# A change to a kernel

A Trainium2 kernel in Tile. Each change is traced through the code before it is run; then its result is given, and at the end why.

## The inputs

From the reference program:

~~~python
D_MODEL = 1024
BATCH = 1
SEQ = 512
DEPTH = 2
HEAD_DIM = 64
N_HEADS = D_MODEL // HEAD_DIM
D_FF = 4 * D_MODEL
DECAY_LORA = 64
AAA_LORA = 64
GATE_LORA = 160
N_SHIFT_MIX = 6
BLOCK_Q = 128
N_A_LAYERS = DEPTH // 2
N_B_LAYERS = DEPTH - N_A_LAYERS
NORM_EPS = 1e-6
GN_EPS = 64e-5
DEPTH_2 = 1
M_HEADS = 4
M_HEAD_DIM = 128
M_WIDTH = M_HEADS * M_HEAD_DIM
M_CHUNK = 128
CONV_WIDTH = 4
N_HEADS_2 = 8
N_KV_GROUPS = 2
N_REP = N_HEADS_2 // N_KV_GROUPS
N_HEAD_DIM = 64
N_WIDTH = N_HEADS_2 * N_HEAD_DIM
N_KV_WIDTH = N_KV_GROUPS * N_HEAD_DIM
CMP_BLOCK = 32
CMP_STRIDE = 16
CMP_HIDDEN = 2 * N_HEAD_DIM
SEL_BLOCK = 64
SEL_TOPK = 16
WINDOW = 512
NSA_Q_BLOCK = 64
REL_BUCKETS = 32
REL_MAX_DIST = 1024
N_BRANCH = 2
BRANCH_WIDTH = 512
D_FF_2 = -(-8 * D_MODEL // (3 * 256)) * 256
RMS_EPS = 1e-6
BIG = 1e9
IN_SIZES = (M_WIDTH, M_WIDTH, M_WIDTH, M_WIDTH, M_HEADS, M_HEADS,
            N_WIDTH, 6 * N_KV_WIDTH, 3 * N_HEADS_2, N_BRANCH * D_MODEL)
D_IN_TOTAL = sum(IN_SIZES)
def setup_inputs(seed=0):
    out = dict(first_inputs(seed))
    for name, value in second_inputs(seed + 1).items():
        if name != "x":
            out[name + "_2"] = value
    return out
def setup_inputs(seed=0):
    import zlib
    import numpy as np
    out = dict(_drawn_inputs(seed))
    spreads = {}
    factors = {'rwkv_w1': 8.0,
     'rwkv_w2': 8.0,
     'rwkv_a0': 4.129,
     'rwkv_a1': 4.284,
     'rwkv_a2': 4.305,
     'rwkv_k_k': 4.366,
     'rwkv_k_a': 3.219,
     'rwkv_lnx_w': 3.779,
     'rwkv_lnx_b': 8.0,
     'kv_norm_g': 4.382,
     'k_norm_g': 7.987,
     'attn_norm_g': 8.0,
     'q_norm_g': 8.0,
     'g_norm_mix_2': 7.857,
     'b_in_2': 3.533,
     'g_mlstm_head_2': 33.513,
     'pe_cmp_2': 5.161,
     'g_norm_ffn_2': 13.249,
     'g_final_2': 22.945}
    for name, (base, spread) in spreads.items():
        noise = np.random.default_rng([zlib.crc32(name.encode()), seed]).standard_normal(out[name].shape)
        drawn = base * np.exp(spread * noise) if base else spread * noise
        out[name] = __import__('jax').numpy.asarray(drawn.astype(out[name].dtype))
    for name, factor in factors.items():
        out[name] = (out[name] * factor).astype(out[name].dtype)
    return out
~~~

## The kernel

This version passes the check below. Parts that the changes do not touch are left out, as marked.

~~~python
from contextlib import ExitStack
import numpy as np
import concourse.bass as bass
import concourse.tile as tile
from concourse import mybir
F32 = mybir.dt.float32
F32R = mybir.dt.float32r
I32 = mybir.dt.int32
AF = mybir.ActivationFunctionType
OP = mybir.AluOpType
AX = mybir.AxisListType
PSUM = bass.MemoryType.PSUM
T, D, KT = 512, 1024, 8
# ... lines 14 to 18 left out
def _constants():
# ... lines 20 to 32 left out
    at = 0
    for name, a in parts.items():
        CONST[name] = (at, a.shape[1])
        at += a.shape[1]
    return np.concatenate(list(parts.values()), 1).astype(np.float32)
PV = {}
# ... lines 39 to 50 left out
def _vectors(i):
    cols, at = [], 0
    def put(name, v):
        nonlocal at
        c = v.reshape(-1, 128).T
        PV[name] = (at, c.shape[1])
        at += c.shape[1]
        cols.append(c)
# ... lines 59 to 69 left out
    b = np.split(i["b_in_2"][0], IN_AT[:-1])
# ... lines 71 to 83 left out
    return np.ascontiguousarray(np.concatenate(cols, 1))
def _cols(w, width=128, rows=128):
    k, m = w.shape
    return w.reshape(k // rows, rows, m // width, width).transpose(2, 1, 0, 3).reshape(m // width, rows, k // rows * width)
def _rows(w, n=512):
    k, m = w.shape
    e = 1024 // n
    return w.reshape(k // 128 // e, e, 128, m // n, n).transpose(3, 0, 2, 1, 4).reshape(-1, 128, 1024)
def _halves(w):
    return np.concatenate([_cols(h).reshape(4, 2, 128, 512).transpose(0, 2, 1, 3).reshape(4, 128, 1024)
                           for h in np.split(w, 2)])
def _layout(i):
# ... lines 96 to 102 left out
    g1 = i["rwkv_g1"][0]
    a["g1"] = np.concatenate([_cols(g1[:, :128]), _cols(g1[:, 128:], 32)], 2)[0]
# ... lines 105 to 108 left out
    for j in range(2):
        a[f"mlp_in{j}"] = _cols(i["mlp_w_in"][j])
        a[f"mlp_out{j}"] = np.concatenate([_cols(g) for g in np.split(i["mlp_w_out"][j], 4)])
# ... lines 112 to 117 left out
    w = np.split(i["w_in_2"][0], IN_AT[:-1], axis=1)
# ... lines 119 to 128 left out
    b = np.split(i["b_in_2"][0], IN_AT[:-1])
# ... lines 130 to 142 left out
class Core:
# ... lines 144 to 147 left out
    def pool(self, name, bufs=1, st=None, **k):
        return (st or self.st).enter_context(self.tc.tile_pool(name=name, bufs=bufs, **k))
    def setup(self):
# ... lines 151 to 153 left out
        self.wst = self.pool("wst", 3)
# ... lines 155 to 158 left out
        self.vec = self.const.tile(list(self.ins["vec"].shape), F32, name="vec")
        self.cst = self.const.tile(list(self.ins["cst"].shape), F32, name="cst")
    def c(self, name):
        at, n = CONST[name]
        return self.cst[:, at:at + n]
    def v(self, name, k):
        at, _ = PV[name]
        return self.vec[:, at + k:at + k + 1]
    def t(self, name, shape=None, dt=F32):
        return self.tmp.tile(shape or [128, T], dt, name=name, tag="t")
    def chunk(self, src, rows=128, cols=1024, pool=None, low=None):
        nc = self.nc
        w = self.wst.tile([128, 1024], F32, name="w")
        h, l = ((pool or self.wsp).tile([128, cols if pool else 1024], F32R, name=n) for n in ("wh", "wl"))
        w, h, l = (z[:rows, :cols] for z in (w, h, l))
        nc.sync.dma_start(out=w, in_=src)
        nc.scalar.activation(h, w, AF.Copy)
        n = cols // 2
        for eng, s in zip(low or (nc.vector, nc.gpsimd), (slice(0, n), slice(n, cols))):
            eng.tensor_tensor(l[:, s], w[:, s], h[:, s].bitcast(F32), op=OP.subtract)
        return h, l
    def split(self, h, l, src, eng=None):
        nc = self.nc
        nc.scalar.activation(h, src, AF.Copy)
        (eng or nc.vector).tensor_tensor(l, src, h.bitcast(F32), op=OP.subtract)
# ... lines 184 to 195 left out
    def fms(self, ws, xs, m=128):
        ps = [self.mm.tile([128, T], F32, name="p") for _ in ws]
        n = len(xs)
        for k, x in enumerate(xs):
            s = slice(k * m, (k + 1) * m)
            for p, w in zip(ps, ws):
                self.mul3(p[:m], (w[0][:, s], w[1][:, s]), x, k == 0, k == n - 1)
        return [p[:m] for p in ps]
    def rsqrt(self, y, x, w):
# ... lines 205 to 207 left out
        for _ in range(3):
# ... lines 209 to 211 left out
    def rms(self, pool, parts, col, row=None, n=T, adds=None):
        nc = self.nc
        acc, last = self.t("acc")[:, :n], None
        for k, x in enumerate(parts):
            if k == 0:
                nc.scalar.activation(acc, x, AF.Square)
            else:
                s = self.t("sq")[:, :n]
                nc.scalar.activation(s, x, AF.Square)
                if adds and k == KT - 1:
                    last = s
                else:
                    (adds or nc.vector).tensor_tensor(acc, acc, s, op=OP.add)
# ... lines 225 to 227 left out
        at = [(i, x) for x in (acc, last) if x is not None for i in range(n)]
# ... lines 229 to 248 left out
    def rwkv(self):
# ... lines 250 to 252 left out
        R = self.pool("rw", st=st)
# ... lines 254 to 258 left out
        gh = R.tile([128, 2, T], F32R, name="gh")
        gl = R.tile([128, 2, T], F32R, name="gl")
        sr = ExitStack()
        R2 = self.pool("rw2", st=sr)
        AR = R2.tile([128, 8, 8, 2, 64], F32, name="AR")
# ... lines 264 to 268 left out
        XH = X.tile([128, KT, T], F32R, name="XH")
        XL = X.tile([128, KT, T], F32R, name="XL")
# ... lines 271 to 274 left out
        ps = ExitStack()
        sm = self.pool("sm", 4, st=ps, space=PSUM)
        land = [AR[:, k].rearrange("p a b c -> p (a b c)")[:, :T] for k in range(KT)]
        xT = ins["xT"].rearrange("(k p) t -> k p t", p=128)
        wa = self.wst.tile([128, 1024], F32, name="w")
# ... lines 280 to 288 left out
        by = W0.tile([128, 2, 8, 2], F32, name="by")
        at = PV["rwkv_norm_g"][0]
# ... lines 291 to 298 left out
        at = PV["w0"][0]
        half = self.vec[:, at:at + 16]
        nc.gpsimd.tensor_scalar(half, half, 0.5, None, op0=OP.mult)
        at = PV["k_a"][0]
# ... lines 303 to 312 left out
        def wa_split(j):
            for e in range(2):
                wa_parts[j, e] = [W0.tile([128, 512], F32R, name=n, bufs=4) for n in ("wah", "wal")]
                self.split(*wa_parts[j, e], wa_x[j, e])
        inner = [sm.tile([128, T], F32, name="s") for _ in range(2)]
        hh = RV.tile([128, KT, T], F32R, name="hh", tag="V")
        def inner_term(k, eng=nc.gpsimd):
            h, l = hh[:, k], W0.tile([128, T], F32R, name="hl", bufs=7)
            self.split(h, l, land[k], eng)
# ... lines 322 to 334 left out
        E = mybir.EngineType
        order = tc.manual_schedule(engines={E.PE, E.Activation, E.DVE, E.Pool})
        order.__enter__()
# ... lines 338 to 344 left out
        cols = lambda n, at: ins["g1"][:, at:at + 8 * n]
        feed = [(ins[n][j], 1024) for n in ("wk", "wr") for j in range(8)]
        feed += [(cols(128, 0), 1024)] + [(ins["wv"][j], 1024) for j in range(8)] + [(ins["g2"][0:128], 1024)]
        feed = iter(feed)
        both = (nc.vector, nc.gpsimd)
        ahead, low = [], [both]
        def fetch(*_):
            w = ahead.pop() if ahead else None
            for src, n in feed:
                ahead.append(self.chunk(src, cols=n, low=low[0]))
                break
            return w
        low[0] = (nc.vector, nc.vector)
        fetch()
        low[0] = both
# ... lines 360 to 365 left out
        def outer_weight(x, name, j):
            w, x = self.wst.tile([128, 1024], F32, name="w"), x.rearrange("p a t -> p (a t)")
# ... lines 368 to 371 left out
            outer_w.append(x)
# ... lines 373 to 376 left out
        class Mix:
            def __init__(self, p, by=nc.scalar, low=both):
                self.p, self.by, self.low, self.a = p, by, low, {}
                self.less = mu[1] if p == 2 else om[:, p // 2]
            def scaled(self, k):
                if k >= KT:
                    return
                self.a[k] = a = Y.tile([128, T], F32, name="mixa", bufs=3)
                x, g = H[:, k, 1:T + 1], self.less[:, k:k + 1]
                if self.by is nc.scalar:
                    nc.scalar.activation(a, x, AF.Copy, scale=g)
                else:
                    nc.gpsimd.tensor_scalar(a, x, g, 0.0, op0=OP.mult, op1=OP.add)
            def added(self, k, eng=nc.vector):
                a, g = self.a[k], core.v("mu", self.p * 8 + k)
                if eng is nc.vector:
                    eng.scalar_tensor_tensor(a, H[:, k, 0:T], g, a, op0=OP.mult, op1=OP.add)
                else:
                    b = Y.tile([128, T], F32, name="mixa", bufs=3)
                    nc.scalar.activation(b, H[:, k, 0:T], AF.Copy, scale=g)
                    eng.tensor_tensor(a, a, b, op=OP.add)
            def split(self, k, between=lambda: None):
                a = self.a.pop(k)
                nc.scalar.activation(XH[:, k], a, AF.Copy)
                between()
                self.low[k % 2].tensor_tensor(XL[:, k], a, XH[:, k].bitcast(F32), op=OP.subtract)
        core = self
        def banks(n=4):
            return [self.mm.tile([128, T], F32, name="p") for _ in range(n)]
        def four(ps, head):
            at = [(k, m) for m in range(4) for k in range(2)] if head else [(k, m) for k in range(2) for m in range(4)]
            at += [(k, m) for k in range(2, 6) for m in range(4)] + [(k, m) for m in range(4) for k in range(6, 8)]
            for n, (k, m) in enumerate(at):
# ... lines 410 to 412 left out
                self.mul3(ps[m], (w[0][:, s], w[1][:, s]), xs[k], k == 0, k == KT - 1)
                yield
        def take(steps, n):
            for _ in range(n):
                next(steps, None)
        th_h, th_l = {}, []
        def outer_input(j):
            hs = slice(64 * j, 64 * j + 64)
            x = wa[hs]
            if j == 0:
                nc.scalar.activation(x, x, AF.Tanh)
                th_l.append(self.t("th_l", dt=F32R))
# ... lines 425 to 434 left out
        def weigh(m):
            E, R, L = AR[:, m, :, 0, :], AR[:, m, :, 1, :], self.t("L")
            K, B = KB[:, m, :, 0, :], KB[:, m, :, 1, :]
# ... lines 438 to 453 left out
            nc.vector.tensor_copy(E[:, :, 1:], R[:, :, :63])
# ... lines 455 to 471 left out
        def normed(m):
# ... lines 473 to 478 left out
            kk3, E, B = c64(V[:, m]), AR[:, m, :, 0, :], KB[:, m, :, 1, :]
            nc.vector.tensor_tensor(V[:, m], V[:, m], n, op=OP.mult)
            nc.gpsimd.tensor_tensor(B, B, kk3, op=OP.mult)
            nc.vector.tensor_tensor(E, E, kk3, op=OP.mult)
# ... lines 483 to 493 left out
        order.__exit__(None, None, None)
        order = tc.manual_schedule(engines={E.PE})
        order.__enter__()
        wa, u = self.t("wa"), self.t("u")
        x = Mix(2, low=(nc.vector, nc.vector))
        shift(0)
        shift(1)
        x.scaled(0)
        p4 = banks()
        dense = four(p4, False)
        for k in range(KT):
            x.scaled(k + 1)
            x.added(k)
            x.split(k, lambda: shift(k + 2))
            take(dense, 4 if k < 6 else 0)
            if k == 2:
# ... lines 510 to 515 left out
                KB = self.pool("rk", st=sk).tile([128, 8, 8, 2, 64], F32, name="KB")
                V = RV.tile([128, KT, T], F32, name="V")
                A3 = V.rearrange("p m (c t) -> p (m c) t", t=64)
            if k == 3:
                outer_weight(gh, "w2", 0)
            if k == 4:
                outer_weight(gl, "a2", 1)
# ... lines 523 to 529 left out
        for m, p in enumerate(p4):
            take(dense, 2)
# ... lines 532 to 536 left out
        dense = four(p4, True)
        x = Mix(0, by=nc.gpsimd)
        def mixes(*ks):
            for k in ks:
                x.added(k)
                x.split(k)
                x.scaled(k + 2)
        def plan(*slots):
            for n, f in slots:
                take(dense, n)
                f()
        plan((2, lambda: (squared(0), go(0))),
             (4, lambda: (squared(1), go(0, 1))),
             (3, lambda: (summed(0), squared(2), go(0, 1), x.scaled(0), x.scaled(1))),
             (4, lambda: (summed(1), squared(3), go(2), mixes(0))),
             (3, lambda: (summed(2), go(1, 2), mixes(1))),
             (4, lambda: (summed(3), go(1, 2, 3), mixes(2))),
             (2, lambda: (rooted(0), go(2, 3))),
             (2, lambda: (mixes(3, 4))))
        for m, p in enumerate(p4):
            take(dense, 2)
            keyed(4 + m, p)
            squared(4 + m)
            if m == 1:
                go(3)
            if m == 2:
                mixes(5)
            if m == 3:
                go(3)
        p4 = banks()
        dense = four(p4, True)
        plan((2, lambda: (mixes(6, 7), normed(0))),
             (3, lambda: (summed(4), normed(1), go(4))),
             (3, lambda: (summed(5), tril(0), go(4))),
             (2, lambda: (summed(6), normed(2), go(4, 5))),
             (2, lambda: (summed(7), tril(1), go(4, 5))),
             (3, lambda: (rooted(4), normed(3), go(5, 6))),
             (3, lambda: (go(5, 6, 7), tril(2))),
             (2, lambda: (tril(3), go(6, 7))),
             (4, lambda: (normed(4), go(6, 7))))
        for m, p in enumerate(p4):
            take(dense, 2)
            received(m, p)
            if m == 1:
                go(7)
            if m == 3:
                normed(5)
        p4 = banks()
        dense = four(p4, True)
        x = Mix(5)
        plan((1, lambda: normed(6)),
             (1, lambda: tril(4)),
             (1, lambda: normed(7)),
             (1, lambda: tril(5)),
             (1, lambda: tril(6)),
             (3, lambda: (tril(7), x.scaled(0), x.scaled(1))))
        N = self.xt.rearrange("p a b -> p (a b)").rearrange("p (t s) -> p t s", s=64)
        idn = self.c("ident")
        both_copy = (lambda out, x: nc.scalar.activation(out, x, AF.Copy), nc.vector.tensor_copy)
        def flip(src, dst, b):
            q = sm.tile([128, 4, 128], F32, name="s")
            for j in range(4):
                nc.tensor.transpose(q[:64, j], src(4 * b + j), idn)
            for o in range(2):
                both_copy[(b + o) % 2](dst(slice(o * 64, o * 64 + 64), slice(4 * b, 4 * b + 4)),
                                       q[:64, :, o * 64:o * 64 + 64])
        for b in range(16):
            flip(lambda t: A3[:, :, t], lambda o, t: N[o, t, :], b)
            if b % 3 == 2:
                take(dense, 1)
            if b == 8:
                mixes(0, 1)
        flat = self.xt.rearrange("p a b -> p (a b)")
        def blocks(t, n, c, m):
            return bass.AP(tensor=flat.tensor, offset=flat.offset + t * 64 + c,
                           ap=[list(flat.ap[0]), [32 * 65, 2], [64, n], [1, m]])
        def substitution():
            for s in range(1, 31):
                n = 31 - s
                w = sub[:, :2 * n * s].rearrange("p (x a b) -> p x a b", x=2, b=s)
                nc.vector.tensor_tensor(w, blocks(s + 1, n, s, 1).to_broadcast([128, 2, n, s]),
                                        blocks(s, 1, 0, s).to_broadcast([128, 2, n, s]), op=OP.mult)
# ... lines 619 to 655 stand in the diff
                p4 = p.rearrange("p (m o n) -> p m o n", o=2, n=64)
                for e in range(2):
                    for o in range(2):
                        dst = V4[o * 64:o * 64 + 64, 2 * i + e, 4 * cb:4 * cb + 4]
                        src = p4[e * 64:e * 64 + 64, :, o]
                        if o == e and cb:
                            nc.vector.tensor_copy(dst, src)
# ... lines 663 to 670 stand in the diff
        order.__exit__(None, None, None)
        order = tc.manual_schedule(engines={E.PE})
        order.__enter__()
        sy.close()
        su = ExitStack()
        UP = self.pool("ru", st=su)
        Ti = H.rearrange("p k t -> p (k t)")[:, :4096].rearrange("p (i t) -> p i t", t=64)
        U = UP.tile([128, 64, 32], F32, name="U")
        def flips():
            for b in range(8):
                flip(lambda x: N[:, :, x], lambda o, x: U[o, :, x].rearrange("p i t -> p t i"), b)
                yield
            for b in range(16):
                flip(lambda t: N[:, t, :], lambda o, t: Ti[o, :, t].rearrange("p i t -> p t i"), b)
                yield
        def first(b):
            q = sm.tile([128, 16, 32], F32, name="s")
            g = self.t("g", [128, 16, 32])
            for j in range(16):
                i = b * 16 + j
                for o in (0, 64):
                    lo = slice(o + 32, o + 64)
                    nc.tensor.matmul(q[o:o + 32, j], lhsT=U[lo, i], rhs=Ti[lo, i, 32:], start=True, stop=True)
            for e, o in enumerate((0, 64)):
                both_copy[e](g[o:o + 32], q[o:o + 32])
            return g
        def second(b, g):
            r = sm.tile([128, 16, 32], F32, name="s")
            for j in range(16):
                i = b * 16 + j
                for o in (0, 64):
                    hi = slice(o, o + 32)
                    nc.tensor.matmul(r[hi, j], lhsT=U[hi, i], rhs=g[hi, j], start=True, stop=True)
            for e, o in enumerate((0, 64)):
                both_copy[e](Ti[o:o + 32, b * 16:b * 16 + 16, 32:], r[o:o + 32])
        dense = values(1)
        w, gb = self.wst.tile([128, 1024], F32, name="w")[:96], self.wst.tile([128, 1024], F32R, name="w")[:96]
        nc.sync.dma_start(out=w, in_=ins["g2"][128:160].unsqueeze(0).to_broadcast([3, 32, 1024]))
        nc.scalar.activation(gb, w, AF.Copy)
        nc.gpsimd.tensor_tensor(gb[64:96], w[64:96], gb[64:96].bitcast(F32), op=OP.subtract)
        for n, _ in enumerate(flips()):
            if n % 2:
                next(dense)
        g = []
        for n, b in enumerate((0, 1, -1, 2, -2, 3, -3)):
            take(dense, 3)
            if b < 0:
                second(-1 - b, g[-1 - b])
            else:
                g.append(first(b))
        for _ in dense:
            pass
        sx.close()
        sc = ExitStack()
        C1 = self.pool("rc", st=sc, side="right")
        C2 = self.pool("rc2", 2, st=sc, side="right")
        lw_t = C1.tile([128, 8, 64], F32, name="lw_t")
        lb_t = C1.tile([128, 8, 64], F32, name="lb_t")
        nc.sync.dma_start(out=lw_t, in_=ins["lnx"][0])
        nc.sync.dma_start(out=lb_t, in_=ins["lnx"][1])
        G = self.xt
        ga = fetch()
        at = PV["r_k"][0]
        rk = self.vec[:, at:at + 8, None]
        halves = [(m, slice(o, o + 64)) for m in range(8) for o in (0, 64)]
        b8 = lambda a: a[:, :, None].to_broadcast([128, 8, 64])
        st8 = [128, 8, 64]
        half_of = (slice(0, 64), slice(64, 128))
        new = lambda: sm.tile(st8, F32, name="s")
        stack = [128, 8, 2, 64]
        def left(c, XA):
            x = C2.tile(st8, F32, name="x", bufs=1)
            for j in range(2):
                q = self.mm.tile([128, 4, 128], F32, name="q", tag="p")
                for m, s in halves[8 * j:8 * j + 8]:
                    nc.tensor.matmul(q[s, m - 4 * j], lhsT=KB[s, m, c, 0],
                                     rhs=AR[s, m, c].rearrange("p a t -> p (a t)"), start=True, stop=True)
                ms = slice(4 * j, 4 * j + 4)
                mask = self.c("both")[:, None, :].to_broadcast([128, 4, 128])
                nc.vector.tensor_tensor(x[:, ms], q[:, :, :64], mask[:, :, :64], op=OP.mult)
# ... lines 751 to 768 left out
        def gate(c):
            p = self.mm.tile([128, T], F32, name="p")
            s = slice(c * 128, c * 128 + 128)
            self.mul3(p, (ga[0][:, s], ga[1][:, s]), (gh[:, 0], gl[:, 0]), True, False)
            nc.tensor.matmul(p, lhsT=gb[:, s], rhs=gh[:96, 1], start=False, stop=True)
# ... lines 774 to 819 left out
        def gated(m, eng, cs):
            z, ts = self.t("z"), slice(cs.start * 64, cs.stop * 64)
            nc.vector.tensor_tensor(c64(z)[:, cs], V4[:, cs, m], c64(G[:, m])[:, cs], op=OP.mult)
            self.split(OH[:, m, ts], OL[:, m, ts], z[:, ts], eng)
# ... lines 824 to 906 left out
        def added(m, p):
            xr = self.t("xr")
            nc.sync.dma_start(out=xr, in_=xT[m])
            nc.vector.tensor_tensor(self.xt[:, m], p, xr, op=OP.add)
# ... lines 911 to 917 left out
        for a in ps2:
            onto(*a, slice(384, 512))
            added(*a[:2])
        for m in range(2, 8):
            p = self.mm.tile([128, T], F32, name="p")
            onto(m, p, self.chunk(ins["wo"][m]), slice(0, 512))
            added(m, p)
        order.__exit__(None, None, None)
# ... lines 926 to 928 left out
        ps.close()
        st.close()
    def mlp(self, j):
# ... lines 932 to 935 left out
        XH = M.tile([128, KT, T], F32R, name="XH")
        XL = M.tile([128, KT, T], F32R, name="XL")
        R2 = M.tile([128, T], F32, name="R2")
        xs = self.scaled(XH, XL, f"mlp_norm_g{j}")
        self.ntag = "n"
        norm = self.residual(self.pool("nm", 2, st=st, space=PSUM), R2)
        w1, w2 = ins[f"mlp_in{j}"], ins[f"mlp_out{j}"]
        ng = w1.shape[0] // G
        hid = {}
        def up(g):
            hh = Hd.tile([128, G, T], F32R, name="hh")
            hl = Hd.tile([128, G, T], F32R, name="hl")
            hid[g] = [(hh[:, k], hl[:, k]) for k in range(G)]
            for m in range(G):
                p = self.fm(self.chunk(w1[g * G + m]), xs)
                r = self.t("r")
                nc.scalar.activation(r, p, AF.Relu)
                nc.vector.tensor_tensor(r, r, r, op=OP.mult)
                self.split(hh[:, m], hl[:, m], r)
                if g == 0 and m in (1, 3, 5):
                    next(norm, None)
        def down(g):
            h = hid.pop(g)
            for m in range(8):
                p = self.fm(self.chunk(w2[g * 8 + m]), h)
                d = self.t("d")
                nc.vector.tensor_tensor(d, p, R2, op=OP.mult)
                nc.vector.tensor_tensor(self.xt[:, m], self.xt[:, m], d, op=OP.add)
        up(0)
        nc.vector.tensor_tensor(R2, R2, R2, op=OP.mult)
        for g in range(1, ng):
            up(g)
            down(g - 1)
        down(ng - 1)
        st.close()
    def scaled(self, XH, XL, gain):
        nc = self.nc
        for k in range(KT):
            g = self.v(gain, k)
            nc.scalar.activation(XH[:, k], self.xt[:, k], AF.Copy, scale=g)
            nc.vector.scalar_tensor_tensor(XL[:, k], self.xt[:, k], g, XH[:, k].bitcast(F32),
                                           op0=OP.mult, op1=OP.subtract)
        return [(XH[:, k], XL[:, k]) for k in range(KT)]
    def fm_steps(self, w, xs, done, base=0):
        if not isinstance(w, tuple):
            w = self.chunk(w)
        p = self.mm.tile([128, T], F32, name="p")
        n = len(xs)
        for k, x in enumerate(xs):
            s = slice(base + k * 128, base + k * 128 + 128)
            self.mul3(p, (w[0][:, s], w[1][:, s]), x, k == 0, k == n - 1)
            yield
        done(p)
    def begin(self, srcs, x, n):
        parts = []
        for src in srcs:
            w = self.chunk(src)
            for e in range(2):
                p = self.mm.tile([128, T], F32, name="p")
                parts.append((w, e, p))
                for k in range(n - 1):
                    s = slice(512 * e + 128 * k, 512 * e + 128 * k + 128)
                    self.mul3(p, (w[0][:, s], w[1][:, s]), x(k), k == 0, False)
                    yield
        def end():
            for w, e, p in parts:
                s = slice(512 * e + 128 * (n - 1), 512 * e + 128 * n)
                self.mul3(p, (w[0][:, s], w[1][:, s]), x(n - 1), False, True)
                yield p
        self.ends = end()
    def tm_steps(self, w, cb, xs, done, n=512, between=None):
        ps = [self.mm.tile([128, n], F32, name="p", tag="p") for _ in range(4)]
        per = 1024 // n
        nch = KT // per
        for j in range(nch):
            if between:
                between(j)
            h, l = w() if callable(w) else self.chunk(w[cb * nch + j])
            for i in range(4):
                ts = slice(i * 128, i * 128 + 128)
                for e in range(per):
                    k = j * per + e
# ... lines 1018 to 1025 stand in the diff
    def log_sigmoid(self, f, n):
        nc = self.nc
        a = self.t("lsa")[:n]
        nc.scalar.activation(a, f, AF.Abs)
        nc.scalar.activation(a, a, AF.Exp, scale=-1.0)
        nc.scalar.activation(a, a, AF.Ln, bias=self.c("ones")[:n, 0:1])
        nc.vector.scalar_tensor_tensor(f, f, 0.0, a, op0=OP.min, op1=OP.subtract)
    def fox(self):
        nc, tc, ins = self.nc, self.tc, self.ins
        st, sx, sf, ps = ExitStack(), ExitStack(), ExitStack(), ExitStack()
        self.small = self.pool("small", 2, st=st)
        X = self.pool("fxs", st=sx, side="right")
        F = self.pool("fx", st=sf)
        QK = self.pool("qk", 8, st=sf)
        Dr = self.pool("fd", st=sf, space=bass.MemoryType.DRAM)
        pS = self.pool("pS", 2, st=ps, space=PSUM)
        pT = self.pool("pT", 1, st=ps, space=PSUM)
        pO = self.pool("pO", 1, st=ps, space=PSUM)
        XH = X.tile([128, KT, T], F32R, name="XH")
        XL = X.tile([128, KT, T], F32R, name="XL")
        qk = [QK.tile([128, 2, T], F32, name="qk") for _ in range(KT)]
        V = F.tile([128, 4, D], F32, name="V")
        row = F.tile([128, T], F32, name="row")
        col = F.tile([128, 4], F32, name="col")
        ct = F.tile([128, 4, 16], F32, name="ct")
        fb = F.tile([16, 1], F32, name="fb")
        gq = F.tile([128, KT], F32, name="gq")
        nc.sync.dma_start(out=fb, in_=ins["f_bias"])
        at = PV["q_norm_g"][0]
        nc.vector.tensor_scalar(gq, self.vec[:, at:at + 8], 0.125, None, op0=OP.mult)
        at = PV["k_norm_g"][0]
        gk = self.vec[:, at:at + 8]
        sz = ExitStack()
        Z = self.pool("fz", 4, st=sz)
        A2 = self.pool("fa2", 2, st=sz)
        idn = self.c("ident")
        self.ntag = "t"
        norm = self.residual(pT, row, col)
        def values(cb, between=None):
            def done(i, p):
                nc.scalar.activation(V[:, i, cb * 512:cb * 512 + 512], p, AF.Copy, scale=col[:, i:i + 1])
            return self.tm_steps(ins["kvw"], 2 + cb, xs, done, between=between)
        def heads(w, cb, j, gain, between):
            zs = [None] * 4
            ss = self.small.tile([128, 4, 8], F32, name="ss")
            def done(i, p):
                z = zs[i] = Z.tile([128, 8, 64], F32, name="z")
                nc.scalar.activation(z, p.rearrange("p (h n) -> p h n", n=64), AF.Copy, scale=col[:, i:i + 1])
                sq = self.t("sq", [128, 8, 64])
                nc.gpsimd.tensor_tensor(sq, z, z, op=OP.mult)
                nc.vector.tensor_reduce(ss[:, i], sq, axis=AX.X, op=OP.add)
            yield from self.tm_steps(w, cb, xs, done, between=between)
            rn = self.small.tile([128, 4, 8], F32, name="rn4")
            rw = self.small.tile([128, 4, 8], F32, name="rw4")
            nc.vector.tensor_scalar(ss, ss, 1.0 / 64, NORM_EPS, op0=OP.mult, op1=OP.add)
            self.rsqrt(rn, ss, rw)
            for i in range(4):
                nc.vector.tensor_tensor(zs[i], zs[i], rn[:, i, :, None].to_broadcast([128, 8, 64]), op=OP.mult)
            def turn():
                for m in range(4):
                    q = pT.tile([128, T], F32, name="t")
                    for i in range(4):
                        nc.tensor.transpose(q[:, i * 128:i * 128 + 128],
                                            zs[i][:, 2 * m:2 * m + 2].rearrange("p h n -> p (h n)"), idn)
                    nc.scalar.activation(qk[cb * 4 + m][:, j], q, AF.Copy, scale=gain[:, cb * 4 + m:cb * 4 + m + 1])
                    yield
            return turn()
        def whole(it):
            try:
                while True:
                    next(it)
            except StopIteration as e:
                return e.value
        def forget():
            f = self.t("f")[:16]
            p = self.fm(self.chunk(ins["wf"], cols=128), xs, 16)
            nc.vector.tensor_tensor(f, p, row[:16], op=OP.mult)
            nc.vector.tensor_scalar(f, f, fb, None, op0=OP.add)
            self.log_sigmoid(f, 16)
            cc = self.t("cc")[:16]
# ... lines 1106 to 1132 left out
        def attention(m):
# ... lines 1134 to 1142 left out
            def sums(i, pt):
                if i == 0:
                    out.append(pO.tile([128, T], F32, name="o"))
# ... lines 1146 to 1151 left out
                if i == 3:
                    x = QK.tile([128, 2, T], F32R, name="qk")
                    xo.append((x[:, 0], x[:, 1]))
                    self.split(x[:, 0], x[:, 1], o)
# ... lines 1156 to 1180 left out
        late = lambda it: lambda j: [next(it, None) for _ in range(2)] if j > 1 else None
        xs = self.scaled(XH, XL, "attn_norm_g")
# ... lines 1183 to 1185 left out
        xs = self.scaled(XH, XL, "kv_norm_g")
        k0 = whole(heads(ins["kvw"], 0, 1, gk, late(q1)))
        cc = forget()
        v0 = values(0, late(k0))
        for _ in range(20):
# ... lines 1191 to 1193 left out
        def rest():
            k1 = yield from heads(ins["kvw"], 1, 1, gk, None)
            v = values(1)
            for n, _ in enumerate(v):
                yield
                if n in (15, 19, 23, 27):
                    next(k1)
            for m in range(4):
                yield from onto(0, m)
            yield from self.begin(ins["awo"][4:6], lambda k: xo[4 + k], 4)
        order = tc.manual_schedule(engines={mybir.EngineType.PE})
        order.__enter__()
        for _ in stack(0):
            pass
        self.weave((s for m in range(8) for s in attention(m)), rest(),
# ... lines 1209 to 1211 left out
        order.__exit__(None, None, None)
# ... lines 1213 to 1215 left out
        ps.close()
# ... lines 1217 to 1219 left out
    def weave(self, attention, dense, rates, lag=4):
        late, then = [], None
        for turn, n in zip(attention, rates):
            late.append(turn)
            for e in range(max(n, 1)):
                if e < n:
                    next(dense, None)
# ... lines 1227 to 1230 left out
        for turn in late:
# ... lines 1232 to 1234 left out
            next(dense, None)
        then()
        for _ in dense:
# ... lines 1238 to 1248 left out
    def turn(self, z, PT, pT):
        nc = self.nc
        q = pT.tile([128, T], F32, name="t")
        n = z.shape[1]
# ... lines 1253 to 1256 left out
    def mixers(self):
        nc, tc, ins = self.nc, self.tc, self.ins
        st, sm, sl, ps = ExitStack(), ExitStack(), ExitStack(), ExitStack()
# ... lines 1260 to 1263 left out
        pS = self.pool("pS", 2, st=ps, space=PSUM)
        pT = self.pool("pT", 1, st=ps, space=PSUM)
        pO = self.pool("pO", 1, st=ps, space=PSUM)
        XH = X.tile([128, KT, T], F32R, name="XH")
        XL = X.tile([128, KT, T], F32R, name="XL")
# ... lines 1269 to 1280 left out
        L = self.pool("lm", st=sm)
# ... lines 1282 to 1289 left out
        xs = self.scaled(XH, XL, "g_norm_mix")
# ... lines 1291 to 1312 left out
        p = self.fm(self.chunk(ins["w_small"], cols=768), xs, 96)
        next(norm, None)
        at = PV["conv"][0]
# ... lines 1316 to 1319 left out
        at = PV["b_merge"][0]
        nc.vector.tensor_scalar(hm, self.vec[:, at:at + 16], 0.5, None, op0=OP.mult)
        at = PV["b_nq"][0]
# ... lines 1323 to 1370 left out
        at = 0
        for n, w in (("mv", 512), ("mo", 512), ("vv", 256), ("gh", 512)):
# ... lines 1373 to 1393 left out
        def mo(i, p):
# ... lines 1395 to 1398 left out
            nc.gpsimd.tensor_tensor(o, o, h4(rows["gh"]), op=OP.mult)
# ... lines 1400 to 1414 left out
        def nsa_inputs():
# ... lines 1416 to 1418 left out
            def kv(j, p):
# ... lines 1420 to 1422 left out
                if j < 2:
                    cmp.append(self.compress(Z, k, j, c2[:, j], kc, vc))
# ... lines 1425 to 1428 left out
            def values(i, p):
                nc.vector.scalar_tensor_tensor(vv[:, i], p, col[:, i:i + 1], rows["vv"], op0=OP.mult, op1=OP.add)
            for j in range(4):
                yield from self.fm_steps(ins["w_kv"][j], xs, lambda p, j=j: kv(j, p))
            for j in range(4):
                for n, _ in enumerate(self.fm_steps(ins["w_nq"][j], xs, lambda p, j=j: query(j, p))):
# ... lines 1435 to 1437 left out
            yield from self.tm_steps(ins["w_vv"], 0, xs, values, 256)
        def mlstm(h):
            q = pS.tile([128, T], F32, name="s")
            nc.tensor.matmul(q, lhsT=idn[:4, h:h + 1].to_broadcast([4, 128]), rhs=nn, start=True, stop=True)
            E = L2.tile([128, 4, 128], F32, name="E")
            for c in range(4):
                nc.vector.tensor_scalar(E[:, c], q[:, ch[c]], tm[:, c, h:h + 1], 0.0, op0=OP.subtract, op1=OP.max)
            nc.scalar.activation(E, E, AF.Exp, scale=-1.0)
            nc.gpsimd.tensor_tensor(E, E, self.c("upper")[:, None, :].to_broadcast([128, 4, 128]), op=OP.mult)
# ... lines 1447 to 1456 left out
            nc.vector.tensor_tensor(E, E, r3(q), op=OP.mult)
# ... lines 1458 to 1468 left out
            qs = [pS.tile([128, 2, 256], F32, name="s") for _ in range(2)]
            r = pO.tile([128, 3, 130], F32, name="o")
            for c in range(4):
                nc.tensor.matmul(qs[c // 2][:, c % 2, :130], lhsT=E[:, c], rhs=Va[:, c, h], start=True, stop=True)
# ... lines 1473 to 1502 left out
        dense = nsa_inputs()
        order = tc.manual_schedule(engines={mybir.EngineType.PE})
        order.__enter__()
        for slot, n in (((0,), 7), ((0, 1), 7), ((0,), 7), ((0, 1), 7), ((1, 2), 7), ((0, 1, 2), 7), ((2, 3), 7),
# ... lines 1507 to 1509 left out
            for _ in range(n):
                next(dense, None)
        for _ in dense:
            pass
        order.__exit__(None, None, None)
# ... lines 1515 to 1545 left out
        def compressed(i):
            n = 8 * i + 7
            qs = [pS.tile([128, 4, 32], F32, name="s") for _ in range(2)]
# ... lines 1549 to 1577 left out
        def attention(r):
# ... lines 1579 to 1583 left out
            def sums(i, b, pt):
                if i + b == 0:
                    out.append(pO.tile([128, T], F32, name="o"))
# ... lines 1587 to 1594 left out
                if i == 3 and b == 1:
                    if r < 2:
                        nc.scalar.activation(Y[:, 4 + r], out[0], AF.Copy)
                    else:
                        self.split(XH[:, 4 + r], XL[:, 4 + r], out[0])
# ... lines 1600 to 1612 left out
        def merges():
# ... lines 1614 to 1620 left out
            for k in range(6):
                self.split(XH[:, k], XL[:, k], Y[:, k])
# ... lines 1623 to 1629 left out
        dense = merges()
        order = tc.manual_schedule(engines={mybir.EngineType.PE})
        order.__enter__()
        for _ in range(20):
            next(dense)
        turns = []
        for i in range(4):
            turns.append(compressed(i))
            for _ in range(6):
                next(dense)
            if i:
                turns.pop(0)()
        for _ in range(4):
            next(dense)
        turns.pop(0)()
        self.weave((s for r in range(4) for s in attention(r)), dense, [2] * 52 + [1] * 12)
# ... lines 1646 to 1651 left out
        def branch(j, p):
# ... lines 1653 to 1655 left out
            self.split(OH[:, j], OL[:, j], a)
        for j, p in enumerate(self.ends):
            branch(j, p)
        order.__exit__(None, None, None)
        wo = []
        for m in range(2, 4):
            w = self.chunk(ins["w_branch"][4 + m])
            for e in range(2):
                p = self.fm(w, xs[4:], base=512 * e)
                if m == 3:
                    with tc.high_priority():
                        wo.append(self.chunk(ins["w_out"][e]))
                branch(2 * m + e, p)
        po = [self.mm.tile([128, T], F32, name="p") for _ in range(2)]
# ... lines 1670 to 1679 left out
        ps.close()
        st.close()
    def compress(self, L, k, j, c2, kc, vc):
# ... lines 1683 to 1693 left out
        at = PV["pe"][0] + 16 * j
# ... lines 1695 to 1698 left out
        for e in range(2):
            w = self.wst.tile([128, 1024], F32, name="w")
# ... lines 1701 to 1727 left out
    def ffn(self, out):
# ... lines 1729 to 1735 left out
        XH = M.tile([128, KT, T], F32R, name="XH")
        XL = M.tile([128, KT, T], F32R, name="XL")
        xs = self.scaled(XH, XL, "g_norm_ffn")
# ... lines 1739 to 1742 left out
        def up(g, n):
# ... lines 1744 to 1747 left out
            for m in range(n):
# ... lines 1749 to 1760 left out
                self.split(hh[:, m], hl[:, m], z)
        def down(g, n):
            h = hid.pop(g)
            for m in range(8):
                p = self.fm(self.chunk(ins[f"w_down{g}"][m], cols=n * 128), h)
# ... lines 1766 to 1775 left out
        ws = [self.chunk(ins["w_down2"][m], cols=768, pool=M) for m in range(8)]
        h = hid.pop(2)
        n = T // 2
        order = tc.manual_schedule(engines={mybir.EngineType.PE})
        order.__enter__()
# ... lines 1781 to 1809 left out
        for _ in normed(slice(n, T), nc.vector, ahead):
            pass
        order.__exit__(None, None, None)
        st.close()
def kernel(**inputs):
# ... lines 1815 to 1818 left out
    ins = {n: nc.dram_tensor("in_" + n, a.shape, mybir.dt.from_np(a.dtype), kind="ExternalInput").ap()
# ... lines 1820 to 1833 left out
~~~

## The check

Each version is built for the chip and then run in the instruction-level simulator with its race detector on. The run must end, and the outputs must be finite and agree with the reference within bounds. A version can fail by a data race, a semaphore race, a deadlock, NaN or inf, wrong values, a read of memory that it has not written, or a refusal by the build. The simulator fills memory that was never written with NaN and refuses most reads of bytes that still belong to an earlier tile. Tile gives a tile its slot at its first write; tiles of one tag take their slots in the order in which the code first writes them, while other ready work may be reordered; a deadlock over slots is found when the kernel is built.

## Change 1, to the kernel above

~~~diff
--- before.py
+++ after.py
@@ -619,37 +619,67 @@
                 nc.vector.tensor_tensor(blocks(s + 1, n, 0, s), blocks(s + 1, n, 0, s), w, op=OP.add)
                 yield
         solve = substitution()
+        order.__exit__(None, None, None)
+        order = tc.manual_schedule(engines={E.PE, E.Activation, E.DVE, E.Pool})
+        order.__enter__()
         take(solve, 2)
-        take(dense, 11)
-        mixes(2, 3, 4, 5)
+        for n, k in ((3, 2), (3, 3), (3, 4), (2, 5)):
+            take(dense, n)
+            x.added(k)
+            x.split(k)
+            if k < 5:
+                x.scaled(k + 2)
+            take(solve, 1)
+        w, h = self.wst.tile([128, 1024], F32, name="w")[:, :256], self.t("g1", dt=F32R)
+        nc.sync.dma_start(out=w, in_=cols(32, 1024))
+        low[0] = (nc.vector, nc.vector)
         for m, p in enumerate(p4):
             take(dense, 2)
             received(4 + m, p)
             take(solve, 1)
-        take(dense, 32)
-        low[0] = (nc.vector, nc.vector)
-        mixes(6, 7)
-        w, h = self.wst.tile([128, 1024], F32, name="w")[:, :256], self.t("g1", dt=F32R)
-        nc.sync.dma_start(out=w, in_=cols(32, 1024))
-        self.split(h[:, :256], h[:, 256:], w)
+            if m == 0:
+                self.split(h[:, :256], h[:, 256:], w)
+            if m == 2:
+                x.scaled(6)
+                x.scaled(7)
+        for k in (6, 7):
+            x.added(k)
+            x.split(k)
         g1 = [(128, fetch()), (32, (h[:, :256], h[:, 256:]))]
         g1 = [(n, w, p[:n]) for (n, w), p in zip(g1, banks(2))]
         y = Mix(3, low=(nc.gpsimd, nc.gpsimd))
+        adds = (nc.vector, nc.gpsimd)
         for k, x in enumerate(xs):
             for n, w, p in g1:
                 s = slice(k * n, k * n + n)
                 self.mul3(p, (w[0][:, s], w[1][:, s]), x, k == 0, k == KT - 1)
-            y.scaled(k)
-            y.added(k, (nc.vector, nc.gpsimd)[k % 2])
-            y.split(k)
-            take(solve, 2)
+            if k > 1:
+                y.split(k - 2)
+            if k < 6:
+                y.scaled(k)
+                y.added(k, adds[k % 2])
+            take(solve, 1)
+        s2 = []
         for j, (n, w, p) in enumerate(g1):
             s = self.t("th")[:n]
             nc.scalar.activation(s, p, AF.Tanh, scale=0.5)
             nc.vector.tensor_scalar(s, s, 0.5, 0.5, op0=OP.mult, op1=OP.add)
-            self.split(gh[:n, j], gl[:n, j], s, nc.gpsimd)
-        nc.scalar.activation(gh[32:64, 1], gl[:32, 1].bitcast(F32), AF.Copy)
-        nc.scalar.activation(gh[64:96, 1], gh[:32, 1].bitcast(F32), AF.Copy)
+            s2.append(s)
+            take(solve, 1)
+        def rest():
+            for k in (6, 7):
+                y.scaled(k)
+                y.added(k, adds[k % 2])
+                yield
+                y.split(k)
+                yield
+            for j, s in enumerate(s2):
+                n = s.shape[0]
+                self.split(gh[:n, j], gl[:n, j], s, nc.gpsimd)
+                yield
+            nc.scalar.activation(gh[32:64, 1], gl[:32, 1].bitcast(F32), AF.Copy)
+            nc.scalar.activation(gh[64:96, 1], gh[:32, 1].bitcast(F32), AF.Copy)
+        rest = rest()
         V4 = V.rearrange("p k t -> p (k t)").rearrange("p (c m n) -> p c m n", m=8, n=64)
         def values(cb):
             def done(i, p):
@@ -663,8 +693,9 @@
                         else:
                             nc.scalar.activation(dst, src, AF.Copy)
             return self.tm_steps(fetch, cb, xs, done)
-        for _ in values(0):
+        for n, _ in enumerate(values(0)):
             take(solve, 1)
+            take(rest, n % 2)
         for _ in solve:
             pass
         nc.gpsimd.memset(flat[:, 0:4096:65], 1.0)
@@ -1018,8 +1049,8 @@
                     s = slice(e * n, e * n + n)
                     self.mul3(ps[i], (xs[k][0][:, ts], xs[k][1][:, ts]), (h[:, s], l[:, s]), k == 0, k == KT - 1)
                     yield
-        for i in range(4):
-            done(i, ps[i])
+                if j == nch - 1:
+                    done(i, ps[i])
     def tm(self, *args, **kw):
         for _ in self.tm_steps(*args, **kw):
             pass
~~~

### Trace

1. Hunks, in order.
 - 619: the PE-only manual schedule becomes PE, Activation, DVE and Pool. The `mixes(2, 3, 4, 5)` block becomes paced `take(dense, n)`, `x.added`, `x.split`, `x.scaled` and solve steps (XH, XL, tag `mixa` with 3 slots).
 - Same hunk: the DMA of the 32-column g1 part (`wst`) moves ahead of `received`, its split into `h` (tag `t`) moves to m == 0, and `x.scaled(6)`, `x.scaled(7)` move to m == 2.
 - g1 loop: `y.split` lags by two, y handles only k < 6, and solve takes one step per trip. The sigmoid results are kept in `s2`. `rest()` holds the mixes for 6 and 7, the gh/gl splits and two copies.
 - 663: `values(0)` drives `rest`.
 - 1018: `tm_steps` calls `done(i, ps[i])` straight after group i in the last j, for every caller.

2. Do the new `x.split(k)` calls overwrite XH[k] while `dense` still needs the old mix? `four(p4, True)` orders its 32 steps as 8 for k = 0, 1; then k = 2 at steps 9-12, k = 3 at 13-16, k = 4 at 17-20, k = 5 at 21-24; then two per m for k = 6, 7. The plan takes 1+1+1+1+1+3 = 8. The flips take one at b = 2, 5, 8, 11, 14, giving 13. `mixes(0, 1)` at b = 8 comes after step 11, so k = 0 and 1 are finished.
 The new pairs give 16 before split(2) (needs 12), 19 before split(3) (needs 16), 22 before split(4) (needs 20), 24 before split(5) (needs 24). The m loop reaches 32 before split(6) and split(7). Every old read is traced before its overwrite, and Tile turns that into a wait. The dropped `take(dense, 32)` had nothing left to issue.

3. Is each `self.a[k]` present when `added(k)` runs? `mixes(0, 1)` made a[2] and a[3]. Trip k = 2 makes a[4], k = 3 makes a[5], and k = 4 makes a[6] because 4 < 5. Trip k = 5 makes none. At m == 2, `x.scaled(6)` makes a second a[6] and `x.scaled(7)` makes a[7]. The first a[6] is a tile written once and never read. Does it hold a slot for ever? A tile's release depends on its accessors, and its only accessor is that activation, so the slot returns. The value of the second a[6] comes from the same H and `less`. This is wasted work, not a fault.

4. Can three `mixa` slots deadlock with four engines held to code order? For x, at k = 4 the live tiles are a5 and a6. At m == 2 they are the new a6 and a7.
 For y: k = 0 has a0; k = 1 has a0, a1 and the temporary b made when `eng` is Pool, three in all. At k = 2 `y.split(0)` comes first, leaving a1, a2. At k = 3 `y.split(1)` comes first, then a2, a3, b: three. At k = 5: a4, a5, b: three. k = 6 and 7 split 4 and 5. In `rest`, a6 is split before a7 and its b appear. The count never exceeds three, and each release is traced before the write that needs it.

5. Does `y.split(k - 2)` destroy the mix that g1 reads? In trip k both g1 products of k are issued before `y.split(k - 2)`, and those for k - 2 were issued two trips earlier. XH[6] and XH[7] are replaced only in `rest`, after the g1 loop. The loop rebinds `x` to pairs from `xs`, but `x.added` and `x.split` for 6 and 7 stand before it and `mixes` is not called after it.

6. Does `values(0)` read XH[6] or XH[7] before y fills them? `tm_steps` with n = 512 has per = 2, nch = 4. Steps n = 0..7 use k = 0, 1; 8..15 use 2, 3; 16..23 use 4, 5; 24..31 use 6, 7. `take(rest, n % 2)` fires at n = 1 (scaled, added 6), 3 (split 6), 5 (scaled, added 7), 7 (split 7), 9 and 11 (gh/gl splits), 13 (two copies, generator ends). XH[7] is written 17 steps ahead of its first use. Further `next(steps, None)` calls do nothing. The copies into gh[32:64] and gh[64:96] follow both splits, and `gate` reads them much later.
 `n = s.shape[0]` gives 128 and 32, which match `gh[:n, j]`. The Pool subtract reads SBUF tiles only, so the ban on Pool access to PSUM is not met.

7. Do `h`, the `th` tiles or the weight stage exhaust slots? `h` is now live through received(5) to received(7), and the two `th` tiles until step 11 of `values(0)`. The visible code between the `th` writes and that step (substitution, Mix, `chunk`, `done`) takes no `t` tile. The bufs of `tmp`, the bodies of `received`, and where `sub` lives are left out, so the total cannot be formed.
 The `wst` tile for the 32 columns is released by its split at m == 0. In `fetch`, a weight is popped and one more chunk is traced; the number of live chunks in code order at g1 and values stays two.

8. Banks: g1's `banks(2)` come after all four `received` calls. The `values(0)` banks come after both Tanh reads, which are traced before `rest`. With the early `done(i)`, Activation or DVE reads bank i while PE writes bank i + 1. Per the Trainium skill's PSUM page different banks do not collide, and each group's last product in bank i is traced before its read. The group is complete, since its k = 7 product has `k == KT - 1`.

9. V and substitution: `done` in `values(0)` writes V4, the same bytes as A3. The A3 flips are all traced before substitution starts, and `normed` before those. Substitution has 30 yields: 2 + 4 + 4 + 8 + 2 = 20 before `values(0)`, which takes the rest, and `for _ in solve` drains it before the diagonal memset.

10. Other callers of `tm_steps`. In fox, `done(0)` now takes a `z` (4 slots) earlier. Are the previous turn's z tiles still needed? `late` runs two turns before j = 2 and two before j = 3, so all four turns are traced before `done(0)` at j = 3. For k1, v0 has to be finished; its closing lines 1191 to 1193 are left out. The early `done` reads `col`: any norm step placed in `between(3)` still precedes it. Lines 1183 to 1185, which advance `norm`, are left out. `values(1)` in `rest` only writes V sooner, on columns 512 and up. The w_vv pass has per = 4, nch = 2, and its last-j test is right too. `heads` reads `ss` after the generator ends, so all four sums exist.

11. Could the new manual region itself hang? Trace order on four engines is a valid execution wherever the tag counts hold, and the counts in step 4 hold. DMA waits only for `wst` slots whose readers are earlier in the code. Exit and re-entry pair correctly with the later `order.__exit__` before `sy.close()`.

12. Weighing: no visible fault. The riskiest new access is the PE read of XH[7] in `values(0)`, now started before y's last mixes. It closes on `take(rest, n % 2)`, which traces split(7) at n = 7 against the first use after n = 24. The remaining doubt is a slot deadlock over tag `t` with `h` held longer, and the left-out norm lines of fox. The forecast is a pass.

Verdict before the run: it passes the check (chance of passing: 84 in 100).

### Result

The version passed the check.

## Why change 1 passed

A near version deadlocked:

~~~text
DeadlockException: Deadlock detected!
Tile w_1874 (needed by I-1877, InstDMACopy from kernel.py::174) is waiting for a slot of tag 'w' (without tag= or offset=, a tile's tag is its name) of pool 'wst' (bufs=3); all of that tag's slots are held by w_1736, w_1795, w_1841.
Tile mixa_1674 (needed by I-1675, InstActivation from kernel.py::396) is waiting for a slot of tag 'mixa' (without tag= or offset=, a tile's tag is its name) of pool 'ry' (bufs=3); all of that tag's slots are held by mixa_1646, mixa_1659, mixa_1672.
If the tiles on a line above must be live at the same time, raise bufs= for their tag or give some of them another tag.
  line 1853, in kernel: with tile.TileContext(nc) as tc:
~~~

From that version to this one:

~~~diff
--- before.py
+++ after.py
@@ -654,7 +654,7 @@
                 s = slice(k * n, k * n + n)
                 self.mul3(p, (w[0][:, s], w[1][:, s]), x, k == 0, k == KT - 1)
-            if k > 2:
-                y.split(k - 3)
-            if k < 5:
+            if k > 1:
+                y.split(k - 2)
+            if k < 6:
                 y.scaled(k)
                 y.added(k, adds[k % 2])
@@ -668,5 +668,5 @@
             take(solve, 1)
         def rest():
-            for k in range(5, KT):
+            for k in (6, 7):
                 y.scaled(k)
                 y.added(k, adds[k % 2])
~~~

The tightest place is tag `mixa`, with `bufs=3`, inside a region where Activation, DVE and Pool also keep code order. An odd k makes `added` take a temporary `b` beside `a`. In this version `y.split(k - 2)` stands before `y.scaled(k)`. Trip 3 therefore holds a2, a3 and b, and trip 5 holds a4, a5 and b, three each time. Trip 7 splits a5 before `rest` starts a6.

In the near version `y.split(k - 3)` frees only a0 at trip 3. Then a1, a2 and a3 fill the slots, and `b` needs a fourth. The message fits: three `mixa` tiles hold all slots, and `mixa_1674`, needed by I-1675, an InstActivation, waits. By count that is the `b` copy in `added`. The split that would free a1 comes later in the held order. The waiting `w_1874` is likely a consequence: Activation also issues the `chunk` copies that read the `wst` tiles.

The deciding rule comes from the message and the code: tiles live at once must not exceed `bufs`, and the release that the waiting write needs may not stand behind it in a held engine order. The near version fails in the build, so nothing of it reaches a chip.

The trace in hindsight. The forecast was right. Step 4 decided it: its live counts for `mixa` recount correctly, including the three tiles at trips 1, 3 and 5, and step 11 draws the right condition from them. Step 12 ranked the read of XH[7] as riskiest, though 17 steps separate its write from its use; the exact fit in step 4 was the narrow margin. Step 7 rested on left-out lines for tag `t` and on an estimate of live weight chunks, step 8 on an unprinted bank count, and step 10 on left-out `norm` and `v0` lines. The pass settles these doubts for the check: no slot deadlock over tag `t` or `wst`, and no fault from the earlier `done`.

To carry over. When a lag between making and consuming tiles is changed under a manual schedule that holds several engines, count the live tiles of the tag at each trip, including temporaries made only on odd trips, and check that the freeing split is traced before the next first write.
